# A change to a kernel

A Trainium2 kernel in raw Bass. Each change is traced through the code before it is run; then its result is given, and at the end why.

## The inputs

From the reference program:

~~~python
D_MODEL = 1024
BATCH = 1
SEQ = 256
DEPTH = 2
CHUNK = 64
Q_BLOCK = 128
EPS = 1e-6
A_HEADS = 4
A_QK_DIM = 32
A_V_DIM = 64
B_HEADS = 6
B_DIM = 64
CONV_WIDTH = 4
C_HEADS = 6
C_Q_LORA = 192
C_KV_LORA = 128
C_NOPE = 64
C_ROPE = 32
C_V_DIM = 64
ROPE_THETA = 10000.0
D_MIX = A_HEADS * A_V_DIM + B_HEADS * B_DIM + C_HEADS * C_V_DIM
IN_SIZES = (A_HEADS * A_QK_DIM, A_HEADS * A_QK_DIM, A_HEADS * A_QK_DIM, A_HEADS * A_QK_DIM, A_HEADS * A_V_DIM,
            B_HEADS * B_DIM, B_HEADS * B_DIM, B_HEADS * B_DIM, B_HEADS * B_DIM, B_HEADS, B_HEADS,
            C_Q_LORA, C_KV_LORA, C_ROPE)
IN_WIDTH = sum(IN_SIZES)
D_FF = 3584
N_EXPERTS = 8
TOP_K = 2
EXPERT_BLOCK = 256
kernel_name = "hybrid_hymba_diff_mlstm_mla_moe_block"
~~~

The reference program's inputs, by name, type and shape:

~~~text
x: float32 [1, 256, 1024]
c: float32 [1, 1024]
positions: int32 [1, 256]
w_ada: float32 [2, 2, 1024, 3072]
b_ada: float32 [2, 2, 3072]
g_norm: float32 [2, 4, 1024]
w_in: float32 [2, 1024, 2668]
w_out: float32 [2, 1024, 1024]
lam_q1: float32 [2, 32]
lam_k1: float32 [2, 32]
lam_q2: float32 [2, 32]
lam_k2: float32 [2, 32]
g_diff: float32 [2, 64]
w_conv: float32 [2, 4, 768]
b_conv: float32 [2, 768]
b_igate: float32 [2, 6]
b_fgate: float32 [2, 6]
g_mlstm: float32 [2, 384]
g_q_lat: float32 [2, 192]
g_kv_lat: float32 [2, 128]
w_uq: float32 [2, 192, 576]
w_ukv: float32 [2, 128, 768]
w_gate_d: float32 [1, 1024, 3584]
w_up_d: float32 [1, 1024, 3584]
w_down_d: float32 [1, 3584, 1024]
w_router: float32 [1, 1024, 8]
b_router: float32 [1, 8]
w_gate_e: float32 [1, 8, 1024, 3584]
w_up_e: float32 [1, 8, 1024, 3584]
w_down_e: float32 [1, 8, 3584, 1024]
~~~

## The kernel

This version passes the check below. Parts that the changes do not touch are left out, as marked.

~~~python
from contextlib import ExitStack
import numpy as np
import concourse.bass as bass
from concourse import mybir
F32 = mybir.dt.float32
F32R = mybir.dt.float32r
I32 = mybir.dt.int32
U32 = mybir.dt.uint32
ALU = mybir.AluOpType
ACT = mybir.ActivationFunctionType
AX = mybir.AxisListType
P = 128
T, D, L = 256, 1024, 2
TB = T // P
KD = D // P
CHUNK, EPS = 64, 1e-6
AH, AQ, AV = 4, 32, 64
BH, BD, CW = 6, 64, 4
CH, CQL, CKV, CN, CR, CV = 6, 192, 128, 64, 32, 64
FF, NE = 3584, 8
# ... lines 21 to 27 left out
SLOTS, SW = 7, 256
FT = FF // P
STAGES = FT // 2
EARLY = SLOTS - D // SW
USES = 3 * STAGES
# ... lines 33 to 35 left out
HI = 3
WIDE = 192
SLOTS_E = 2 * SLOTS
C_ID, C_TRI, C_CAUS, C_MU, C_MK, C_IOTA, C_ROT, C_FREQ, C_SEL, C_END = 0, 128, 256, 384, 512, 640, 1152, 1184, 1185, 1193
PAIRS = 2 * T
# ... lines 41 to 62 left out
def weight_uses():
# ... lines 64 to 79 left out
    for s in range(STAGES):
# ... lines 81 to 83 left out
        uses.append(("down", 0, s))
# ... lines 85 to 88 left out
def expert_uses():
    uses = []
    for s in range(STAGES):
        uses += [("gu", s, 0), ("gu", s, 1)]
        if s:
            uses.append(("down", s - 1))
    return uses + [("down", STAGES - 1)]
def pack_weights(inputs):
# ... lines 97 to 101 left out
    for kind, a, b in weight_uses():
# ... lines 103 to 108 left out
        elif kind == "down":
# ... lines 110 to 113 left out
def pack_experts(inputs):
    uses = expert_uses()
    out = np.empty((NE, len(uses), P, KD * SW), np.float32)
    tall = {k: inputs[f"w_{k}_e"][0].reshape(NE, KD, P, STAGES, SW) for k in ("gate", "up")}
    flat = inputs["w_down_e"][0].reshape(NE, STAGES, 2, P, D)
    for i, (kind, s, *half) in enumerate(uses):
        if kind == "down":
            out[:, i].reshape(NE, P, 2, D)[...] = flat[:, s].transpose(0, 2, 1, 3)
        else:
            for g, name in enumerate(("gate", "up")):
                k = slice(half[0] * KD // 2, (half[0] + 1) * KD // 2)
# ... lines 125 to 183 left out
def build(nc, ap, out, ypairs):
# ... lines 185 to 188 left out
    expert_at = {u: i for i, u in enumerate(expert_list)}
    assert len(expert_list) == USES and USES % SLOTS_E == 0
# ... lines 191 to 196 left out
    with ExitStack() as ctx:
        def sb(name, shape, dt=F32):
            return ctx.enter_context(nc.sbuf_tensor(name, shape, dt))
        def ps(name, shape):
            return ctx.enter_context(nc.psum_tensor(name, shape, F32))
        def sem(name):
            return ctx.enter_context(nc.semaphore(name))
# ... lines 204 to 211 left out
        with nc.sbuf_tensor("ring_parts", [P, SLOTS, KD * SW], F32R) as ring_parts:
            pass
        ring = sb("ring", [P, SLOTS, KD, SW])
        xT = sb("xT", [P, KD, T])
        hT = sb("hT", [P, KD, T])
        with nc.sbuf_tensor("scr_parts", [P, KD * T], F32R) as scr_parts:
            pass
        scr = sb("scr", [P, KD, T])
        with nc.sbuf_tensor("h_parts", [P, 2, KD, T], F32R) as h_parts:
            pass
        tok = sb("tok", [P, TB, D])
        mixT = sb("mixT", [P, KD, T])
        con = sb("con", [P, C_END])
# ... lines 225 to 238 stand in the diff
        lam_in = sb("lam_in", [AQ, 4, L])
        lam_pr = sb("lam_pr", [AQ, 2, L])
        lam_e = sb("lam_e", [P, 2, L])
        lam_v = sb("lam_v", [P, L, 2])
# ... lines 243 to 263 left out
        with nc.sbuf_tensor("parts", [P, ARENA], F32R) as parts:
# ... lines 265 to 319 left out
        h_hi, h_lo = h_parts[:, 0, :, :], h_parts[:, 1, :, :]
# ... lines 321 to 324 left out
        sel = cut_parts("ffn", TB, PAIRS)
        cut("ffn", KD * SW - TB * PAIRS)
        w_hi_e = [scr_parts[:, :], parts[:, 0:KD * SW], cut_parts("ffn", KD * SW)]
        assert len(w_hi_e) == HI
        x_hi, x_lo = ([h_parts[:, i, :, j * P:(j + 1) * P] for j in range(TB)] for i in range(2))
# ... lines 330 to 334 left out
        xs = cut("ffn", KD * PAIRS + PAIRS)
# ... lines 336 to 345 left out
        zero8 = cut("route", NE)
        slot = cut("route", 2 * TB)
        msq = cut("route", TB)
        rstd = cut("route", TB)
# ... lines 350 to 356 stand in the diff
        y2 = tok
        ring_at = top["ffn"]
        ring_e = [ring[:, (n_before + i) % SLOTS, :, :] for i in range(SLOTS)] + [cut("ffn", KD, SW) for _ in range(SLOTS_E - SLOTS)]
        w_lo_e = [ring_parts[:, (n_before + i) % SLOTS, :] for i in range(SLOTS)]
        w_lo_e += [parts[:, ring_at + i * KD * SW:ring_at + (i + 1) * KD * SW] for i in range(SLOTS_E - SLOTS)]
# ... lines 362 to 366 left out
        iota = con[:, C_IOTA:C_IOTA + PAIRS]
# ... lines 368 to 382 left out
        params = [(prow[a:b, i, :], src) for i, rows_ in enumerate((rows1, rows2)) for a, b, src in rows_]
# ... lines 384 to 398 left out
        landed_e = [sem(f"landed_e{i}") for i in range(SLOTS_E)]
# ... lines 400 to 444 left out
        gu_full = sem("gu_full")
        silu_done = sem("silu_done")
        act_ready = sem("act_ready")
# ... lines 448 to 452 left out
        hlo_ready = sem("hlo_ready")
        table_ready = sem("table_ready")
        sel_ready = sem("sel_ready")
        xg_full = sem("xg_full")
# ... lines 457 to 462 stand in the diff
        end_full = sem("end_full")
        y1_scaled = sem("y1_scaled")
        y_summed = sem("y_summed")
        ysq_ready = sem("ysq_ready")
        msq_ready = sem("msq_ready")
        end_rstd = sem("end_rstd")
        conv_hi = sem("conv_hi")
        conv_lo = sem("conv_lo")
        x_split = sem("x_split")
        hi_used = sem("hi_used")
# ... lines 473 to 481 left out
        KINDS = ("gate", "up", "down")
        def dense_use(kind, s):
            return 3 * s + KINDS.index(kind)
        def split_free(d):
            s, kind = divmod(d - SPLITS, 3)
            return (down_done if kind == 2 else gu_full), 2 * s + 2
        def split_after(t):
            s = t // 2 + 1
            if s == STAGES:
                return []
            return [dense_use("down", s)] if t % 2 else [dense_use("gate", s), dense_use("up", s)]
# ... lines 493 to 496 left out
        def experts(eng, name, emit, first_variant=128):
# ... lines 498 to 504 left out
            with nc.body(label("next"), valid_engines=own):
                eng.reg_add(turn, turn, 1)
                eng.br_lt(turn, NE, on_true=label("pick"), on_false=label("done"))
# ... lines 508 to 524 left out
            nc.switch_bb(label("done"))
        def blocks(n):
            return [(j, min(P, n - j * P)) for j in range((n + P - 1) // P)]
        def gate_up_of(m, u):
            w = SW if m > 32 else P
            if m == P:
                return PG[:, u % 2, 0:w], PG[:, u % 2, w:2 * w], slice(0, P), w
            return PG[0:P // 2, u % 2, 0:w], PG[P // 2:P, u % 2, 0:w], slice(P // 2, P), w
# ... lines 533 to 537 left out
        def units(n):
            bl = blocks(n)
            return [(s * len(bl) + j, s, j, m) for s in range(STAGES) for j, m in bl]
# ... lines 541 to 546 left out
        def at_unit(e, n, u):
            return e * FT + (FT + (u + 1) * (2 // len(blocks(n))))
        def at_own(e, n, u):
            return e * FT + (u + 1) * (2 // len(blocks(n)))
        def turns(n):
            bl = [(j, m) for j, m in blocks(n)]
            return [(i, j, m) for i, (j, m) in enumerate(sorted(bl, key=lambda x: x[1]))]
# ... lines 554 to 563 left out
        def _(sp):
# ... lines 565 to 573 left out
            for u, (kind, a, b) in enumerate(uses):
                if u >= SLOTS:
                    sp.wait_ge(*last_reader(*uses[u - SLOTS]))
# ... lines 577 to 582 left out
                src = ap["weights"][0:1, at:at + P * n].rearrange("o (p c) -> p (o c)", p=P)
                if n < KD * SW:
                    src = src.rearrange("p (k c) -> p k c", k=KD)
                at += P * n
                sp.dma_start(slot, src).then_inc(landed[slot_of[u]], 16)
            def expert_use(i, e):
                slot = ring_e[i % SLOTS_E].rearrange("p k c -> p (k c)")
                src = ap["experts"][bass.ds(e * (USES * P) + i * P, P), :]
                sp.dma_start(slot, src).then_inc(landed_e[i % SLOTS_E], 16)
            def last_use(i, e):
                kind, s = expert_list[(i - SLOTS_E) % USES][0:2]
                return down_done if kind == "down" else gu_full, e * FT + ((FT if i >= SLOTS_E else 0) + 2 * s + 2)
            for i in range(EARLY):
                sp.wait_ge(*last_reader(*uses[n_before - SLOTS + i]))
                expert_use(i, 0)
            sp.wait_ge(y_full, 3)
            with sp.Fori(0, NE - 1) as e:
                for i in range(EARLY, USES):
                    sp.wait_ge(*last_use(i, e))
                    expert_use(i, e)
                for i in range(EARLY):
                    sp.wait_ge(*last_use(i, e + 1))
                    expert_use(i, e + 1)
# ... lines 606 to 611 stand in the diff
            sp.wait_ge(out_done, 16 * TB)
        @block.tensor
        def _(pe):
            mm = nc.tensor.matmul
# ... lines 616 to 633 left out
            def stats(kind, n, q):
# ... lines 635 to 645 left out
                for b in range(TB):
                    last = mm(bank[:, b:b + 1], s4[:, b * P:(b + 1) * P], ones[:, 0:1], start=True, stop=True)
# ... lines 648 to 651 left out
                for b in range(TB):
                    last = mm(bank[:, b * P:(b + 1) * P], ones[:, :], diag[:, b, :], start=True, stop=True)
# ... lines 654 to 679 left out
            def split_product(out_, w, x, c, first, last):
                c = slice(c, c + P)
# ... lines 682 to 696 left out
            def down_tile(t):
                d = dense_use("down", t // 2)
                pe.wait_ge(split_lo, d + 1)
                for k in range(KD):
                    last = split_product(Yk[:, k, :], d % SPLITS, (act_hi[:, t % 2, :], act_lo[:, t % 2, :]),
                                         t % 2 * D + k * P, t == 0 and k % 2 == 0, t == FT - 1)
                return last
            def mixer(l):
# ... lines 705 to 726 left out
                def a_unit(h, b):
# ... lines 728 to 730 left out
                    r = slice(AQ * h, AQ * (h + 1))
# ... lines 732 to 838 left out
                for i in range(4):
                    bank = take_sc((("rot", i), l))
                    src = qall[CN:CN + CR, 2 * i:2 * i + 2, :].rearrange("p h t -> p (h t)") if i < 3 else zT[CN:CN + CR, :]
                    n = 2 * T if i < 3 else T
                    mm(bank[CN:CN + CR, 0:n], rot, src, start=True, stop=True).then_inc(sc_full, 1)
# ... lines 844 to 888 left out
                for h in range(BH):
# ... lines 890 to 897 left out
                    r = slice(BD * (h % 2), BD * (h % 2) + BD)
# ... lines 899 to 944 left out
                for c in range(D // SW):
                    s = slot("out", c)
                    for j in range(2):
                        for k in range(KD):
                            last = mm(Yk[:, 2 * c + j, :], ring[:, s, k, j * P:(j + 1) * P], mixT[:, k, :],
# ... lines 950 to 974 left out
            for t in range(FT + 1):
                if t < FT:
                    if t >= 2:
                        pe.wait_ge(act_ready, t - 1)
                    gu_tile(t).then_inc(gu_full, 1)
                if t == 3:
                    ada_columns(ADA_DENSE)
                if t >= 1:
                    pe.wait_ge(act_ready, t)
# ... lines 984 to 1005 left out
            for b in range(TB):
                last = mm(bank[:, b * NE:(b + 1) * NE], s4[:, b * P:(b + 1) * P], strip_sum, start=True, stop=True)
# ... lines 1008 to 1020 left out
            for k in range(KD):
                f = slice(k * P, (k + 1) * P)
# ... lines 1023 to 1028 left out
            pe.sem_inc(ye_ready, 2)
            def landed_unit(e, *unit):
                i = expert_at[unit]
                pe.wait_ge(landed_e[i % SLOTS_E], e * (16 * USES // SLOTS_E) + 16 * (i // SLOTS_E + 1))
                return ring_e[i % SLOTS_E].rearrange("p k c -> p (k c)")
            def turn(e, n, u, m):
                pe.wait_ge(act_ready, at_unit(e, n, u))
                if u >= 2:
                    pe.wait_ge(at_ready, at_own(e, n, u - 2))
                r, width = gate_up_of(m, u)[2:]
                for f in range(width // P):
                    last = mm(tr[u % 2][:, f * P:(f + 1) * P], actK[r, u % 2, f * P:(f + 1) * P], ident[r, :],
# ... lines 1041 to 1046 stand in the diff
                        pe.wait_ge(act_ready, at_unit(e, n, s - 2))
                    bank = PG[:, s % 2, :]
                    width = gate_up_of(n, s)[3]
                    for k in range(KD):
                        for i in range(P // n):
                            last = mm(bank[i * n:(i + 1) * n, 0:width], xe[:, k, 0:n],
                                      w[k // 4][:, k % 4, i * width:(i + 1) * width], start=(k == 0), stop=(k == KD - 1))
                    last.then_inc(gu_full, 2)
                def down(s):
                    w = landed_unit(e, "down", s).rearrange("p (f c) -> p f c", f=2)
                    pe.wait_ge(at_ready, at_own(e, n, s))
                    if s == 0:
                        pe.wait_ge(ye_ready, e * 2 + 2)
                    for f in range(2):
                        for o, c, width in outputs(0, n):
                            last = mm(o, actT[:, s % 2, f, 0:n], w[:, f, c:c + width],
                                      start=(s == 0 and f == 0), stop=(s == STAGES - 1 and f == 1))
                    last.then_inc(down_done, 2)
                for i in range(STAGES + 2):
                    if i < STAGES:
                        gate_up(i)
                    if 1 <= i <= STAGES:
# ... lines 1069 to 1085 stand in the diff
                        for k in range(KD // 2):
# ... lines 1087 to 1092 stand in the diff
                            last = mm(bank[:, 0:n], lo[:, k, i // 2, i % 2, :], h_parts[:, 0, h * KD // 2 + k, 0:n],
                                      start=False, stop=(h == 1 and k == KD // 2 - 1), skip_group_check=True)
                    if h == 1:
                        last.then_inc(gu_full, 2)
                def down_rest(s):
                    w = landed_unit(e, "down", s).rearrange("p (f c) -> p f c", f=2)
                    pe.wait_ge(act_ready, e * FT + FT + 2 * s + 2)
                    if s == 0:
                        pe.wait_ge(ye_ready, e * 2 + 2)
                    for f in range(2):
                        for o, c, width in outputs(1, n - P):
                            last = mm(o, wide_act[:, f, P:n], w[:, f, c:c + width],
                                      start=(s == 0 and f == 0), stop=(s == STAGES - 1 and f == 1))
                    last.then_inc(down_done, 1)
                def down_part(s, a, w, opens=False, closes=False):
                    w = w.rearrange("p (f c) -> p f c", f=2)
                    for f in range(2):
                        for o, c, width in outputs(0, P):
                            last = mm(o, a[:, s % 2, f, :], w[:, f, c:c + width],
                                      start=(opens and s == 0 and f == 0), stop=(closes and s == STAGES - 1 and f == 1))
                    return last
                def down(s):
                    q = expert_at["down", s]
                    hi_ready(e, q)
                    pe.wait_ge(at_ready, e * FT + 2 * s + 2)
                    down_part(s, at_hi, w_hi_e[q % HI], opens=True)
# ... lines 1119 to 1136 stand in the diff
                step = 2 // len(bl)
                def gate_up_part(s, h, x, w, opens=False, closes=False):
                    w = w.rearrange("p (k c) -> p k c", k=KD // 2)
                    for i, j, m in bl:
                        bank = PG[:, (s * len(bl) + i) % 2, :]
                        for k in range(KD // 2):
                            last = mm(bank, x[j][:, h * KD // 2 + k, :], w[:, k, :],
                                      start=(opens and k == 0), stop=(closes and k == KD // 2 - 1))
# ... lines 1145 to 1166 stand in the diff
                        u = s * len(bl) + i
                        for f in range(2):
                            for o, c, width in outputs(j, m):
                                last = mm(o, a[:, u % 2, f, :], w[:, f, c:c + width],
                                          start=(opens and s == 0 and f == 0), stop=(closes and s == STAGES - 1 and f == 1))
                        if closes:
                            last.then_inc(down_done, step)
                    return last
                def down(s):
                    q = expert_at["down", s]
                    if s == 0:
                        pe.wait_ge(ye_ready, e * 2 + 2)
                    hi_ready(e, q)
                    pe.wait_ge(at_ready, at_own(e, n, s * len(bl) + len(bl) - 1))
                    down_part(s, at_hi, w_hi_e[q % HI], opens=True)
                    down_part(s, at_lo, w_hi_e[q % HI]).then_inc(hi_used, 1)
                    lo_ready(e, q)
                    down_part(s, at_hi, w_lo_e[q % SLOTS_E], closes=True)
                for s in range(STAGES + 1):
                    if s < STAGES:
                        gate_up(s)
                    if s:
                        down(s - 1)
                    if s < STAGES:
                        for i, j, m in bl:
                            turn(e, n, s * len(bl) + i, m)
            def expert(e, n):
                pe.wait_ge(xe_ready, e + 1)
# ... lines 1195 to 1207 left out
        def _(act_e):
# ... lines 1209 to 1236 left out
            def mixer(l):
# ... lines 1238 to 1339 left out
                run(mixT[:, 0:2, :], bank.rearrange("p (a t) -> p a t", a=2), ACT.Copy, scale=gd[:, l:l + 1]).then_inc(free, 1)
                bank, free = tr_item("mt3")
                run(mixT[:, 6:8, :], bank.rearrange("p (a t) -> p a t", a=2), ACT.Copy).then_inc(free, 1)
            ae.dma_start(con[:, :], ap["consts"]).then_inc(x_in, 16)
            ae.dma_start(tok[:, :, :], ap["x"][0].rearrange("(b p) d -> p b d", p=P)).then_inc(x_in, 16)
            with nc.allow_non_contiguous_dma(reason="a few hundred single parameters, once"):
                for dst, src in params:
                    ae.dma_start(dst, src).then_inc(param_in, 16)
# ... lines 1348 to 1376 left out
            for i in range(2):
                k = slice(i * KD // 2, (i + 1) * KD // 2)
# ... lines 1379 to 1382 left out
            for t in range(FT):
                ae.wait_ge(gu_full, t + 1)
                if t >= 2:
                    ae.wait_ge(act_ready, t - 1)
# ... lines 1387 to 1391 left out
            squares_post(1, down_done, FT)
# ... lines 1393 to 1406 left out
            for k in range(0, KD, 2):
                ae.wait_ge(xg_full, k + 1)
                run(xs[:, k * PAIRS:(k + 1) * PAIRS], xg_banks[k], ACT.Copy).then_inc(xs_ready, 1)
            for b in range(TB):
                ae.sem_inc(y_stored[b], 16)
            ae.wait_ge(table_ready, 1)
            ae.wait_ge(xs_ready, KD)
            def silu(e, n, u, m):
                gate, up, r, width = gate_up_of(m, u)
                ae.wait_ge(gu_full, at_unit(e, n, u))
# ... lines 1417 to 1425 stand in the diff
            def turned_hi(e, n, u, m):
                ae.wait_ge(tp_full, at_own(e, n, u))
                if u >= 2:
                    ae.wait_ge(down_done, at_unit(e, n, u - 2))
                run(at_hi[:, u % 2, :, 0:m], turned_of(m, u), ACT.Copy).then_inc(athi_ready, 2 // len(blocks(n)))
# ... lines 1431 to 1437 stand in the diff
                def evict(s):
                    ae.wait_ge(gu_full, e * FT + FT + 2 * s + 2)
                    for i, pair in enumerate((PG, TRB)):
                        last = run(wide_lo[:, 2 * i:2 * i + 2, 0:n], pair[:, :, n:2 * n], ACT.Copy)
                    last.then_inc(low_copied, 1)
                    ae.wait_ge(act_ready, e * FT + FT + 2 * s + 1)
# ... lines 1444 to 1451 stand in the diff
                    elif s < STAGES - 1:
                        weights_hi(e, expert_at["gu", s + 1, 0])
                    evict(s)
                    if 0 < s < STAGES - 1:
                        weights_hi(e, expert_at["gu", s + 1, 1])
                    weights_hi(e, expert_at["down", s])
# ... lines 1458 to 1465 stand in the diff
                    while done < min(3 * s + 5, USES):
                        weights_hi(e, done)
                        done += 1
                    for i, j, m in bl:
                        turned_hi(e, n, s * len(bl) + i, m)
                    if done < USES:
                        weights_hi(e, done)
                        done += 1
# ... lines 1474 to 1479 stand in the diff
                for j, m in blocks(n):
                    for piece, c, width in outputs(j, m):
                        if c < D // 2:
                            last = run(yeK[0:m, j, c:c + width], piece, ACT.Copy)
                last.then_inc(ye_ready, 1)
                ae.wait_ge(ye_ready, e * 2 + 4)
                start = ae.value_load(first[0:1, bass.ds(e, 1)], min_val=0, max_val=PAIRS)
                for j, m in blocks(n):
# ... lines 1488 to 1493 stand in the diff
                run(y1[:, b, :], y1[:, b, :], ACT.Copy, scale=gt2[:, b, 0:1]).then_inc(y1_scaled, 1)
            for b in range(TB):
                ae.wait_ge(y_summed, b + 1)
                run(mixT[:, 4 * b:4 * b + 4, :].rearrange("p k t -> p (k t)"), y2[:, b, :], ACT.Square,
                    accum_out=msq[:, b:b + 1]).then_inc(ysq_ready, 1)
        @block.vector
        def _(ve):
# ... lines 1501 to 1515 left out
            def mean(kind, n):
                bank, free = tr_item(kind, n, "partial")
                V.tensor_copy(s4[:, :], bank[:, 0:T]).then_inc(free, 1)
# ... lines 1519 to 1521 left out
                for b in range(TB):
                    last = V.tensor_scalar(diag[:, b, :], ident, root_[:, b:b + 1], None, ALU.mult)
# ... lines 1524 to 1545 left out
            def ada(third):
# ... lines 1547 to 1551 left out
                m = slice(g * KD, (g + 1) * KD)
# ... lines 1553 to 1561 left out
            def mixer(l):
# ... lines 1563 to 1632 left out
                G = slice(0, BH)
                zero = scr[G, 7, :]
                mark(V.scalar_tensor_tensor(g_f[G, :], g_f[G, :], 0.0, g_e[G, :], ALU.min, ALU.subtract))
                settle()
                mark(V.tensor_tensor_scan(g_b[G, :], g_f[G, :], zero, 0.0, ALU.add, ALU.add))
# ... lines 1638 to 1644 left out
                V.tensor_scalar(g_m[G, :], g_m[G, :], -1.0, None, ALU.mult).then_inc(gates_ready, 1)
# ... lines 1646 to 1748 left out
                V.tensor_copy(mixT[:, 5, :], bank[:, T:2 * T]).then_inc(free, 1)
# ... lines 1750 to 1787 left out
            for l in range(L):
                mark(V.tensor_tensor(lam_v[:, l, 1:2], lam_e[:, 1, l:l + 1], lam_e[:, 0, l:l + 1], ALU.subtract))
# ... lines 1790 to 1801 left out
            def split(d):
                ve.wait_ge(split_hi, d + 1)
                V.tensor_tensor(w_lo[d % SPLITS],
                                ring[:, slot_of[slot_of_dense(d)], :, :].rearrange("p k c -> p (k c)"),
                                w_hi[d % SPLITS].bitcast(F32), ALU.subtract).then_inc(split_lo, 1)
            for i in range(2):
                k = slice(i * KD // 2, (i + 1) * KD // 2)
                ve.wait_ge(h_hi_ready, i + 1)
                V.tensor_tensor(h_lo[:, k, :], hT[:, k, :], h_hi[:, k, :].bitcast(F32), ALU.subtract).then_inc(h_lo_ready, 1)
            for d in range(3):
                split(d)
            for t in range(FT):
# ... lines 1814 to 1820 left out
                V.tensor_tensor(act_lo[:, t % 2, :], act[:, t % 2, :], act_hi[:, t % 2, :].bitcast(F32),
                                ALU.subtract).then_inc(act_ready, 1)
# ... lines 1823 to 1832 left out
            V.tensor_copy(s4[:, :], bank[:, 0:T]).then_inc(free, 1)
# ... lines 1834 to 1843 left out
            V.tensor_tensor(gt2[:, :, 0:1], mx8[:, :, 1:2], mx8[:, :, 0:1], ALU.subtract).then_inc(gap_ready, 1)
# ... lines 1845 to 1852 left out
            for q in range(4):
                o = slice((q % 2) * 512, (q % 2 + 1) * 512)
                ve.wait_ge(htok_ready, q + 1)
                V.tensor_tensor(htok_lo[:, q // 2, o], Y[:, q, :], htok_hi[:, q // 2, o].bitcast(F32),
                                ALU.subtract).then_inc(hlo_ready, 1)
# ... lines 1858 to 1862 left out
            mark(V.tensor_tensor(upto, upto, total, ALU.subtract))
# ... lines 1864 to 1884 left out
            ve.sem_inc(table_ready, 1)
# ... lines 1886 to 1892 left out
            for k in range(1, KD, 2):
                ve.wait_ge(xg_full, k + 1)
                V.tensor_copy(xs[:, k * PAIRS:(k + 1) * PAIRS], xg_banks[k]).then_inc(xs_ready, 1)
            def gated(e, n, u, m):
                gate, up, r, width = gate_up_of(m, u)
                ve.wait_ge(silu_done, at_unit(e, n, u))
                V.tensor_tensor(actK[r, u % 2, 0:width], up, sgK[r, u % 2, 0:width],
                                ALU.mult).then_inc(act_ready, 2 // len(blocks(n)))
            def weights_lo(e, q):
                ve.wait_ge(conv_hi, e * USES + q + 1)
                V.tensor_tensor(w_lo_e[q % SLOTS_E], ring_e[q % SLOTS_E].rearrange("p k c -> p (k c)"),
                                w_hi_e[q % HI].bitcast(F32), ALU.subtract).then_inc(conv_lo, 1)
            def turned_lo(e, n, u, m):
# ... lines 1906 to 1908 left out
                V.tensor_tensor(at_lo[:, u % 2, :, 0:m], turned_of(m, u), at_hi[:, u % 2, :, 0:m].bitcast(F32),
                                ALU.subtract).then_inc(at_ready, 2 // len(blocks(n)))
            def turned_whole(e, n, u, m):
                ve.wait_ge(tp_full, at_own(e, n, u))
# ... lines 1913 to 1930 stand in the diff
                        ve.wait_ge(at_ready, e * FT + 2 * s)
                    for f, pair in enumerate((PG, TRB)):
                        last = V.tensor_tensor(wide_gu[:, f, :, 0:n], pair[:, :, 0:n], wide_lo[:, 2 * f:2 * f + 2, 0:n], ALU.add)
                    last.then_inc(act_ready, 1)
                    ve.wait_ge(silu_done, e * FT + FT + 2 * s + 2)
                    V.tensor_tensor(wide_act[:, :, 0:n], wide_act[:, :, 0:n], wide_gu[:, :, 0, 0:n],
                                    ALU.mult).then_inc(act_ready, 1)
                    ve.wait_ge(athi_ready, e * FT + 2 * s + 2)
                    V.tensor_tensor(at_lo[:, s % 2, :, :], wide_act[:, :, 0:P], at_hi[:, s % 2, :, :].bitcast(F32),
                                    ALU.subtract).then_inc(at_ready, 2)
                def down_lo(s):
                    ve.wait_ge(down_done, e * FT + FT + 2 * s + 1)
                    weights_lo(e, expert_at["down", s])
                for q in range(HI):
                    weights_lo(e, q)
                for s in range(STAGES):
                    if s == 0:
                        weights_lo(e, expert_at["gu", 1, 1])
                    else:
                        down_lo(s - 1)
                        if s < STAGES - 1:
                            weights_lo(e, expert_at["gu", s + 1, 0])
                    gated_wide(s)
                    if 0 < s < STAGES - 1:
                        weights_lo(e, expert_at["gu", s + 1, 1])
# ... lines 1956 to 1968 stand in the diff
                for s in range(STAGES):
                    for i, j, m in bl:
                        gated(e, n, s * len(bl) + i, m)
                    while done < min(3 * s + 5, USES):
                        weights_lo(e, done)
                        done += 1
                    for i, j, m in bl:
                        turned_lo(e, n, s * len(bl) + i, m)
                    if done < USES:
                        weights_lo(e, done)
# ... lines 1979 to 1984 stand in the diff
                for j, m in blocks(n):
                    for piece, c, width in outputs(j, m):
# ... lines 1987 to 1992 stand in the diff
            for b in range(TB):
                ve.wait_ge(y1_scaled, b + 1)
                ve.wait_ge(y_back[b], 32)
                V.scalar_tensor_tensor(y2[:, b, :], y2[:, b, :], gt2[:, b, 3:4], y1[:, b, :], ALU.mult,
# ... lines 1997 to 2013 left out
        def _(po):
            G = nc.gpsimd
            def roots(name, n):
                G.tensor_tensor(rs[:, MS[name], 0:n], ms[:, MS[name], 0:n], half[:, 0:n], ALU.pow).then_inc(rstd_ready, 1)
            def norm_roots(kind, n):
                po.wait_ge(*tr_done(kind, n, "total"))
                G.tensor_tensor(root_[:, :], meps[:, :], half[:, 0:TB], ALU.pow).then_inc(rstd_ready, 1)
            def update(n):
                for k in range(KD // 2):
                    po.wait_ge(upd_ready, KD * n + k + 1)
                    G.tensor_tensor(xT[:, k, :], xT[:, k, :], scr[:, k, :], ALU.add).then_inc(x_upd, 1)
            def mixer(l):
                for b in range(TB):
                    po.wait_ge(*pj_done(f"lat{b}", l))
                G.tensor_copy(latn[:, :, 320:352], lat[:, :, LATW - CR:LATW]).then_inc(kr_ready, 1)
                po.wait_ge(mean_ready, 3 * l + 1)
                po.wait_ge(kr_ready, l + 1)
                roots(("c", l), 4)
                R = slice(CN, CN + CR)
                cs = cos[R, :].rearrange("p (o t) -> p o t", o=1)
                po.wait_ge(*pj_done("uq1", l))
                po.wait_ge(*pj_done("uq2", l))
                po.wait_ge(rope_set, 2)
                po.wait_ge(rstd_ready, RS[("c", l)] + 1)
                G.tensor_tensor(qcos[R, 0:CH, :], qall[R, :, :], cs.to_broadcast([CR, CH, T]), ALU.mult).then_inc(qcos_ready, 1)
                G.tensor_tensor(qcos[R, CH, :], zT[R, :], cos[R, :], ALU.mult).then_inc(qcos_ready, 1)
                po.wait_ge(*sc_done("rot", 3, l))
                po.wait_ge(qcos_ready, 2 * (l + 1))
                G.tensor_copy(kall[R, :, :], kro[R, :].rearrange("p (o t) -> p o t", o=1).to_broadcast([CR, CH, T])).then_inc(rope_done, 1)
                po.wait_ge(obt_tanh, l + 1)
                po.wait_ge(rope_done, l + 1)
                G.tensor_scalar(obt, obt, 1.0, 0.5, ALU.add, ALU.mult).then_inc(obt_ready, 1)
                po.wait_ge(mean_ready, 3 * l + 2)
                roots(("a", l), 8)
                po.wait_ge(mean_ready, 3 * l + 3)
                roots(("b", l), 12)
            G.memset(ones[:, :], 1.0).then_inc(const_set, 1)
            G.memset(half[:, :], -0.5).then_inc(const_set, 1)
            G.memset(ccol[:, :, :], 0.0).then_inc(const_set, 1)
            G.memset(wr[:, :, NE:32], 0.0).then_inc(const_set, 1)
            po.wait_ge(const_set, 4)
# ... lines 2055 to 2063 left out
            po.wait_ge(y_full, 3)
            G.memset(xs[:, KD * PAIRS:], 0.0).then_inc(pad_zero, 1)
            po.wait_ge(pad_zero, 1)
            po.wait_ge(xs_ready, KD)
            po.wait_ge(table_ready, 1)
            with po.Fori(0, NE) as e:
# ... lines 2070 to 2076 stand in the diff
            for b in range(TB):
                po.wait_ge(y_stored[b], 16 * NE + 16)
            for b in range(TB):
                for c, to in enumerate((y1, y2)):
                    po.indirect_dma_start(to[:, b, :], None, ypairs[0:PAIRS, :],
                                          bass.IndirectOffsetOnAxis(row_of[:, 2 * b + c:2 * b + c + 1], 0)).then_inc(y_back[b], 16)
            for b in range(TB):
                po.wait_ge(msq_ready, b + 1)
                G.tensor_tensor(rstd[:, b:b + 1], msq[:, b:b + 1], half[:, 0:1], ALU.pow).then_inc(end_rstd, 1)
# ... lines 2086 to 2088 left out
def kernel(**inputs):
# ... lines 2090 to 2100 left out
    ypairs = nc.dram_tensor("ypairs", (PAIRS + T, D), F32, kind="Internal").ap()
# ... lines 2102 to 2104 left out
~~~

## The check

Each version is built for the chip and then run in the instruction-level simulator with its race detector on. The run must end, and the outputs must be finite and agree with the reference within bounds. A version can fail by a data race, a semaphore race, a deadlock, NaN or inf, wrong values, a read of memory that it has not written, or a refusal by the build. The simulator fills memory that was never written with NaN and refuses most reads of bytes that still belong to an earlier tile.

## Change 1, to the kernel above

~~~diff
--- before.py
+++ after.py
@@ -225,14 +225,15 @@
         ones = sb("ones", [P, P])
         pcol = sb("pcol", [P, 2, P])
         ccol = sb("ccol", [P, KD, 32])
-        s4 = sb("s4", [P, T])
+        strip = sb("strip", [P, 2 * T])
+        s4 = strip[:, 0:T]
         with nc.sbuf_tensor("arow_parts", [P, 2 * SW], F32R) as arow_parts:
             pass
         arow = sb("arow", [P, 2, SW])
         prow = arow[:, :, 0:P]
         meps = sb("meps", [P, TB])
         root_ = sb("root_", [P, TB])
-        diag = sb("diag", [P, TB, P])
+        diag = strip[:, T:2 * T].rearrange("p (b t) -> p b t", b=TB)
         mod = sb("mod", [P, 2 * L, 24])
         gs = sb("gs", [P, 2 * L, KD])
         gg = sb("gg", [P, 2 * L, KD])
@@ -350,7 +351,7 @@
         wide_lo = con[:, C_TRI:C_TRI + 4 * WIDE].rearrange("p (b t) -> p b t", b=4)
         wide_gu = shaped(rope[:, 0:4 * WIDE], 2, 2, WIDE)
         wide_act = wide_gu[:, :, 1, :]
-        xe = mixT
+        xe = strip[:, :].rearrange("p (k t) -> p k t", k=KD)
         yeK = hT.rearrange("p k t -> p (k t)").rearrange("p (b d) -> p b d", b=TB)
         htok_hi, htok_lo = (h_parts[:, i, :, :].rearrange("p k t -> p (k t)").rearrange("p (b d) -> p b d", b=TB) for i in range(2))
         y1 = scr.rearrange("p k t -> p (k t)").rearrange("p (b d) -> p b d", b=TB)
@@ -457,6 +458,7 @@
         xs_ready = sem("xs_ready")
         pad_zero = sem("pad_zero")
         xe_ready = sem("xe_ready")
+        xr_ready = sem("xr_ready")
         y_stored = [sem(f"y_stored{i}") for i in range(TB)]
         y_back = [sem(f"y_back{i}") for i in range(TB)]
         diag8_ready = sem("diag8_ready")
@@ -606,6 +608,9 @@
             for i in range(EARLY, USES):
                 sp.wait_ge(*last_use(i, NE - 1))
                 expert_use(i, NE - 1)
+            for i in range(HI):
+                sp.wait_ge(*last_use(i, NE))
+                sp.sem_inc(landed_e[i], 16)
             for b in range(TB):
                 sp.wait_ge(out_ready, b + 1)
                 sp.dma_start(out[0][b * P:(b + 1) * P, :], y1[:, b, :]).then_inc(out_done, 16)
@@ -1041,6 +1046,7 @@
                               start=True, stop=True)
                 last.then_inc(tp_full, 2 // len(blocks(n)))
             def expert_whole(e, n):
+                pe.sem_inc(hi_used, USES)
                 def gate_up(s):
                     w = [landed_unit(e, "gu", s, h).rearrange("p (k c) -> p k c", k=KD // 2) for h in range(2)]
                     if s >= 2:
@@ -1069,17 +1075,15 @@
                         turn(e, n, i - 1, n)
                     if i >= 2:
                         down(i - 2)
-                pe.sem_inc(hi_used, USES)
             def hi_ready(e, q):
                 pe.wait_ge(conv_hi, e * USES + q + 1)
             def lo_ready(e, q):
                 pe.wait_ge(conv_lo, e * USES + q + 1)
             def expert_wide(e, n):
                 banks = [PG[:, 0, :], PG[:, 1, :], tr[0], tr[1]]
-                def gate_up_half(s, h):
+                def gate_up_high(s, h):
                     q = expert_at["gu", s, h]
                     hi = w_hi_e[q % HI].rearrange("p (k g f c) -> p k f g c", k=KD // 2, g=2, f=2)
-                    lo = w_lo_e[q % SLOTS_E].rearrange("p (k g f c) -> p k f g c", k=KD // 2, g=2, f=2)
                     hi_ready(e, q)
                     for i, bank in enumerate(banks):
                         both = bank[:, 0:2 * n].rearrange("p (v t) -> p v t", v=2)
@@ -1087,6 +1091,9 @@
                             last = mm(both, hi[:, k, i // 2, i % 2, :], h_parts[:, :, h * KD // 2 + k, 0:n],
                                       start=(h == 0 and k == 0), stop=False, skip_group_check=True)
                     last.then_inc(hi_used, 1)
+                def gate_up_low(s, h):
+                    q = expert_at["gu", s, h]
+                    lo = w_lo_e[q % SLOTS_E].rearrange("p (k g f c) -> p k f g c", k=KD // 2, g=2, f=2)
                     lo_ready(e, q)
                     for i, bank in enumerate(banks):
                         for k in range(KD // 2):
@@ -1119,18 +1126,21 @@
                     down_part(s, at_lo, w_hi_e[q % HI]).then_inc(hi_used, 1)
                     lo_ready(e, q)
                     down_part(s, at_hi, w_lo_e[q % SLOTS_E], closes=True).then_inc(down_done, 1)
-                pe.wait_ge(x_split, e * 4 + 4)
-                for s in range(STAGES + 1):
+                pe.wait_ge(x_split, e * 6 + 4)
+                gate_up_high(0, 0)
+                gate_up_high(0, 1)
+                gate_up_low(0, 0)
+                gate_up_low(0, 1)
+                for s in range(1, STAGES + 1):
                     if s < STAGES:
-                        if s:
-                            pe.wait_ge(act_ready, e * FT + FT + 2 * s - 1)
-                        gate_up_half(s, 0)
-                    if s:
-                        down_rest(s - 1)
+                        pe.wait_ge(act_ready, e * FT + FT + 2 * s - 1)
+                        gate_up_high(s, 0)
+                        gate_up_low(s, 0)
+                    down_rest(s - 1)
                     if s < STAGES:
-                        gate_up_half(s, 1)
-                    if s:
-                        down(s - 1)
+                        gate_up_high(s, 1)
+                        gate_up_low(s, 1)
+                    down(s - 1)
                 pe.sem_inc(tp_full, FT)
             def expert_split(e, n):
                 bl = turns(n)
@@ -1145,22 +1155,30 @@
                         if closes:
                             last.then_inc(gu_full, step)
                     return last
+                def gate_up_high(s, h):
+                    q = expert_at["gu", s, h]
+                    hi_ready(e, q)
+                    gate_up_part(s, h, x_hi, w_hi_e[q % HI], opens=(h == 0))
+                    gate_up_part(s, h, x_lo, w_hi_e[q % HI]).then_inc(hi_used, 1)
+                def gate_up_low(s, h):
+                    q = expert_at["gu", s, h]
+                    lo_ready(e, q)
+                    gate_up_part(s, h, x_hi, w_lo_e[q % SLOTS_E], closes=(h == 1))
                 def gate_up(s):
                     for i, j, m in bl:
                         u = s * len(bl) + i
                         if u >= 2:
                             pe.wait_ge(act_ready, at_unit(e, n, u - 2))
-                    for h in range(2):
-                        q = expert_at["gu", s, h]
-                        hi_ready(e, q)
-                        if s == 0 and h == 0:
-                            pe.wait_ge(x_split, e * 4 + 2)
-                        gate_up_part(s, h, x_hi, w_hi_e[q % HI], opens=(h == 0))
-                        if s == 0 and h == 0:
-                            pe.wait_ge(x_split, e * 4 + 4)
-                        gate_up_part(s, h, x_lo, w_hi_e[q % HI]).then_inc(hi_used, 1)
-                        lo_ready(e, q)
-                        gate_up_part(s, h, x_hi, w_lo_e[q % SLOTS_E], closes=(h == 1))
+                    if s == 0:
+                        pe.wait_ge(x_split, e * 6 + (4 if n == P else 6))
+                        gate_up_high(s, 0)
+                        gate_up_high(s, 1)
+                        gate_up_low(s, 0)
+                    else:
+                        gate_up_high(s, 0)
+                        gate_up_low(s, 0)
+                        gate_up_high(s, 1)
+                    gate_up_low(s, 1)
                 def down_part(s, a, w, opens=False, closes=False):
                     w = w.rearrange("p (f c) -> p f c", f=2)
                     for i, j, m in bl:
@@ -1417,9 +1435,9 @@
                 if u >= 2:
                     ae.wait_ge(act_ready, at_unit(e, n, u - 2))
                 run(sgK[r, u % 2, 0:width], gate, ACT.Silu).then_inc(silu_done, 2 // len(blocks(n)))
-            def weights_hi(e, q):
+            def weights_hi(e, q, not_first=True):
                 ae.wait_ge(landed_e[q % SLOTS_E], e * (16 * USES // SLOTS_E) + 16 * (q // SLOTS_E + 1))
-                if q >= HI:
+                if q >= HI or not_first:
                     ae.wait_ge(hi_used, e * USES + (q - HI + 1))
                     ae.wait_ge(conv_lo, e * USES + (q - HI + 1))
                 run(w_hi_e[q % HI], ring_e[q % SLOTS_E].rearrange("p k c -> p (k c)"), ACT.Copy).then_inc(conv_hi, 1)
@@ -1431,7 +1449,7 @@
             def expert_whole(e, n):
                 for u, s, j, m in units(n):
                     silu(e, n, u, m)
-                ae.sem_inc(conv_hi, USES)
+                ae.sem_inc(conv_hi, USES - HI)
                 ae.sem_inc(athi_ready, FT)
                 ae.sem_inc(low_copied, STAGES)
             def expert_wide(e, n):
@@ -1444,8 +1462,6 @@
                     run(wide_gu[:, :, 0, 0:n], wide_gu[:, :, 0, 0:n], ACT.Silu).then_inc(silu_done, 2)
                     ae.wait_ge(act_ready, e * FT + FT + 2 * s + 2)
                     run(at_hi[:, s % 2, :, :], wide_act[:, :, 0:P], ACT.Copy).then_inc(athi_ready, 2)
-                for q in range(HI):
-                    weights_hi(e, q)
                 for s in range(STAGES):
                     if s == 0:
                         weights_hi(e, expert_at["gu", 1, 1])
@@ -1458,8 +1474,7 @@
             def expert_split(e, n):
                 bl = turns(n)
                 done = HI + 1
-                for q in range(done):
-                    weights_hi(e, q)
+                weights_hi(e, HI)
                 for s in range(STAGES):
                     for i, j, m in bl:
                         silu(e, n, s * len(bl) + i, m)
@@ -1474,6 +1489,8 @@
                 ae.sem_inc(low_copied, STAGES)
             def expert(e, n):
                 (expert_whole if n < P else expert_split if n % P == 0 else expert_wide)(e, n)
+                for q in range(HI):
+                    weights_hi(e + 1, q)
                 ae.wait_ge(down_done, e * FT + 2 * FT)
                 for b in range(TB):
                     ae.wait_ge(y_stored[b], e * 16 + 16)
@@ -1488,6 +1505,8 @@
                     ae.dma_start(ypairs[bass.ds(start + j * P, m), :], yeK[0:m, j, :]).then_inc(y_stored[j], 16)
                 if len(blocks(n)) == 1:
                     ae.sem_inc(y_stored[1], 16)
+            for q in range(HI):
+                weights_hi(0, q, not_first=False)
             experts(ae, "act", expert)
             for b in range(TB):
                 ae.wait_ge(y_back[b], 32)
@@ -1913,18 +1932,21 @@
                 if u >= 2:
                     ve.wait_ge(down_done, at_unit(e, n, u - 2))
                 V.tensor_copy(actT[:, u % 2, :, 0:m], turned_of(m, u)).then_inc(at_ready, 2 // len(blocks(n)))
+            def tokens_split(e):
+                ve.wait_ge(xr_ready, e + 1)
+                c = slice(0, WIDE)
+                V.tensor_copy(h_parts[:, 0, :, c], mixT[:, :, c]).then_inc(x_split, 2)
+                ve.wait_ge(x_split, e * 6 + 2)
+                V.tensor_tensor(h_parts[:, 1, :, c], mixT[:, :, c], h_parts[:, 0, :, c].bitcast(F32),
+                                ALU.subtract).then_inc(x_split, 2)
             def expert_whole(e, n):
+                ve.sem_inc(conv_lo, USES)
+                ve.sem_inc(x_split, 2)
                 for u, s, j, m in units(n):
                     gated(e, n, u, m)
                     turned_whole(e, n, u, m)
-                ve.sem_inc(conv_lo, USES)
-                ve.sem_inc(x_split, 4)
             def expert_wide(e, n):
-                ve.wait_ge(xe_ready, e + 1)
-                V.tensor_copy(h_parts[:, 0, :, 0:n], xe[:, :, 0:n]).then_inc(x_split, 2)
-                ve.wait_ge(x_split, e * 4 + 2)
-                V.tensor_tensor(h_parts[:, 1, :, 0:n], xe[:, :, 0:n], h_parts[:, 0, :, 0:n].bitcast(F32),
-                                ALU.subtract).then_inc(x_split, 2)
+                ve.sem_inc(x_split, 2)
                 def gated_wide(s):
                     ve.wait_ge(low_copied, e * STAGES + (s + 1))
                     if s:
@@ -1956,13 +1978,14 @@
                 down_lo(STAGES - 1)
             def expert_split(e, n):
                 bl = turns(n)
-                ve.wait_ge(xe_ready, e + 1)
-                for i, j, m in bl:
-                    V.tensor_copy(x_hi[j], xe[:, :, j * P:(j + 1) * P]).then_inc(x_split, 2 // len(bl))
-                ve.wait_ge(x_split, e * 4 + 2)
-                for i, j, m in bl:
-                    V.tensor_tensor(x_lo[j], xe[:, :, j * P:(j + 1) * P], x_hi[j].bitcast(F32),
-                                    ALU.subtract).then_inc(x_split, 2 // len(bl))
+                if n > WIDE:
+                    c = slice(WIDE, n)
+                    V.tensor_copy(h_parts[:, 0, :, c], mixT[:, :, c]).then_inc(x_split, 1)
+                    ve.wait_ge(x_split, e * 6 + 5)
+                    V.tensor_tensor(h_parts[:, 1, :, c], mixT[:, :, c], h_parts[:, 0, :, c].bitcast(F32),
+                                    ALU.subtract).then_inc(x_split, 1)
+                else:
+                    ve.sem_inc(x_split, 2)
                 done = HI + 1
                 for q in range(done):
                     weights_lo(e, q)
@@ -1979,6 +2002,7 @@
                         done += 1
             def expert(e, n):
                 (expert_whole if n < P else expert_split if n % P == 0 else expert_wide)(e, n)
+                tokens_split(e + 1)
                 ve.wait_ge(down_done, e * FT + 2 * FT)
                 for b in range(TB):
                     ve.wait_ge(y_stored[b], e * 16 + 16)
@@ -1987,6 +2011,7 @@
                         if c >= D // 2:
                             last = V.tensor_copy(yeK[0:m, j, c:c + width], piece)
                 last.then_inc(ye_ready, 1)
+            tokens_split(0)
             experts(ve, "dve", expert)
             def halves(banks):
                 return [(banks[i], slice(i * 512, (i + 1) * 512)) for i in range(2)]
@@ -2070,7 +2095,12 @@
                 start = po.value_load(first[0:1, bass.ds(e, 1)], min_val=0, max_val=PAIRS)
                 po.wait_ge(gu_full, e * FT + FT)
                 src = xs[:, bass.ds(start, KD * PAIRS)].rearrange("p (k s) -> p k s", k=KD)
-                G.tensor_copy(xe[:, :, :], src[:, :, 0:T]).then_inc(xe_ready, 1)
+                po.wait_ge(x_split, e * 6)
+                G.tensor_copy(xe, src[:, :, 0:P // 2]).then_inc(xe_ready, 1)
+                G.tensor_copy(mixT[:, :, :], src[:, :, 0:T]).then_inc(xr_ready, 1)
+            po.sem_inc(xr_ready, 1)
+            po.wait_ge(x_split, 6 * NE + 4)
+            po.wait_ge(conv_hi, USES * NE + HI)
             po.wait_ge(down_done, FT * NE + FT)
             for k in range(KD):
                 G.tensor_scalar(diag8[:, k, :], ident, gg[:, 3, k:k + 1], None, ALU.mult).then_inc(diag8_ready, 1)
~~~

### Trace

1. Hunks in order.
- `strip` [P,512] replaces `s4` and `diag`, which become its halves.
- `xe` moves from `mixT` to `strip`, viewed [P,8,64].
- `xr_ready` is new.
- SP gains three waits and `sem_inc(landed_e[i], 16)` at its tail.
- PE: `hi_used` moves to the head of `expert_whole`. `gate_up_half` is split into high and low in wide, and the inline products of `gate_up` are in split. The `x_split` stride goes from 4 to 6.
- ACT: `weights_hi` gains `not_first`. Uses 0..2 of expert e+1 are converted at the end of expert e, with a prelude for expert 0. Whole adds `USES - HI`.
- DVE: `tokens_split` runs one expert ahead, `conv_lo` moves to the head of whole, and split only handles columns 192..255.
- GpSimd: two copies (`xe`, `mixT`), a wait on `x_split`, and a tail `sem_inc` with waits.

2. Space and shape. The 256+256 floats of `s4` and `diag` become 512, so there is no growth. `xe` is 8×64, and `expert_whole` reads `xe[:, k, 0:n]`. Its PSUM rows `P // 2` and `range(P // n)` suit n of 64 or less. GpSimd reads and writes SBUF only, which is legal. `s4` and `diag` are read by PE before routing. GpSimd first writes `xe` after `xs_ready, KD` and `table_ready`, which follow routing. This closes.

3. Constants: FT=28, STAGES=14, USES=42, SLOTS_E=14, EARLY=3=HI. The use list is gu(0,0)=0, gu(0,1)=1, gu(1,0)=2, gu(1,1)=3, down0=4, gu(2,0)=5, …, down12=40, down13=41. `conv_hi`: the prelude gives 3, and each expert adds 39+3. After expert 0 it is 45, and after expert 7 it is 339 = `USES * NE + HI`. `hi_used` and `conv_lo` gain 42 per expert. Counts agree.

4. Does PE still consume high parts in list order? Wide: high 0, high 1, low 0, low 1, then (1,0)=2, (1,1)=3, down0=4. Split gives the same. `start` is only at h==0, k==0 and `stop` is in the last low part, so accumulation stays one group. ACT's use 3 needs `hi_used` 42e+1, which high 0 supplies without any low part. No cycle.

5. `x_split`: `tokens_split(0)` brings 2, then 4. Each variant adds 2, giving 6. For n=256, the DVE wait 6e+5 needs 2+2+1, and PE waits for 6e+6. GpSimd's next `mixT` copy waits for 6(e+1) and for `gu_full` of expert e, so both the token split and PE's reads of the parts are over. The last `tokens_split(8)` takes its `xr_ready` from `po.sem_inc(xr_ready, 1)`, with no wait for expert 7's `gu_full`. However, DVE has by then passed `silu_done` for all stages of expert 7, and that follows `gu_full`. The count closes.

6. Tail: `weights_hi(8, q)` waits for landed_e 8·48+16=400. SP supplies the last 16 after `last_use(i, NE)`, i.e. uses 28..30 of expert 7, so the DMA increments came earlier. It writes `w_hi_e[0]`, which is `scr_parts`. GpSimd waits for `conv_hi` 339 and `x_split` 52 before filling y1 and y2. Ordered.

7. Deadlock of the tails: ACT's `weights_hi(e+1, 2)` needs `hi_used` 42(e+1), i.e. down13's high product. That needs `at_ready`, which DVE gives before its own tail. SP's early loads need uses 28..30 only. No cycle.

8. Is an increment by `sem_inc` ordered after an engine increment still in flight? In wide, and in split with n=128, DVE issues `ve.sem_inc(x_split, 2)` after `tokens_split`'s subtraction, whose own `.then_inc(x_split, 2)` may be pending. PE waits only for 6e+4, and 2+2 from the copy and the `sem_inc` also reaches that. The Trainium skill (PSUM, engine against sequencer instructions) says that a sequencer increment can fire before a dispatched engine instruction ends. The tail `po.sem_inc(xr_ready, 1)` against the wait for 8 has the same form. How the checker models `sem_inc` is not shown, so this stays a possible fault.

9. Now the new reads of the ring. `weights_hi(e+1, q)` reads `ring_e[q]` for q=0..2 whatever variant expert e+1 turns out to be. Who holds SP back from refilling those slots? SP's use 14+q of an expert writes slot q after `last_use(14 + q, e)`. Use 14 maps to use 0, gu(0,0), giving `gu_full >= e*28 + 28 + 2`. Use 15 gives the same, and use 16 maps to gu(1,0), giving +4.

10. If expert e is split or wide, PE's product waits for `conv_hi` and `conv_lo`, so `gu_full` follows ACT's read. If expert e is whole, `gate_up(0)` waits on `landed_unit` (the DMA) and nothing of ACT. Before it come `xe_ready` and `pe.sem_inc(hi_used, USES)`. `gate_up(1)` likewise has no `act_ready` wait, since that begins at s >= 2, and it runs before `turn(0)`. So `gu_full` reaches +2 and +4 with no dependence on `weights_hi(e, 0..2)`.

11. Could another route order it? `xe_ready` comes from GpSimd, which waited for `gu_full` of e-1 and `x_split` 6e. The latter is from DVE before its token split, and neither follows ACT's conversion. SP's earlier waits, uses 3..13, concern PE's completions in expert e-1 alone. ACT's later signals (`silu_done` through `act_ready`, `ye_ready`) reach PE only at `turn(0)` and `down(0)`, after both `gu_full` increments. `conv_hi` has waiters in DVE's `weights_lo`, in PE's `hi_ready` and at GpSimd's end; none of them runs in a whole expert.

12. Concretely, if expert 0 is whole: ACT's prelude reads slot 0 (2048 floats), slot 1, slot 2. PE multiplies straight from slots 0 and 1 and raises `gu_full` to 30, and SP issues use 14 into slot 0. Nothing makes that DMA wait for ACT's read. The old code had no such read: a whole expert never ran `weights_hi`. With 512 pairs over 8 experts the mean is 64 rows, so a whole expert is very likely.

13. Does it corrupt values? In a whole expert the converted copy is unused, since `expert_whole` uses the ring itself. So the fault is the unordered access rather than a wrong number.

14. Same-place overwrite of `w_hi_e[q]` by ACT after a whole expert: both writes are ACT's, which the Trainium skill calls strict FIFO, and the silu chain lies between. The left-out lines of `experts` could hold a synchronisation, but its printed parts are per engine (`valid_engines=own`).

15. Weighing: the strongest finding is SP's refill of ring slots 0..2 against ACT's early conversion when the next expert is whole, met in any run with such an expert. The mixed increments of `x_split`, `hi_used` and `xr_ready` rank second. The forecast is a data race on the ring.

Verdict before the run: it fails with a data race (chance of passing: 24 in 100).

### Result

The version failed with a data race.

~~~text
RaceCondition: Single-core race (core 0)
WRITE(ring) without proper synchronization with prior op READ(ring) which is Activation instruction #334, but this WRITE is only synchronized with Activation instructions through #333. The current op is SDMA packets on HWDGE queue of SP (qSPDynamicHW) engines 0,1,2,3,4,5,6,7,8,9,10,11,12,13,14,15 (#136 on engine 0).
Prior Instruction I-12148 : ACT Activation wait:S[landed_e0]>=16 out=[dt.float32r@scr_parts_set:[[2048, 128], [1, 2048]]] in=[dt.float32@ring_set+6144:[[14336, 128], [1, 2048]], 0, 1, 0] func=ActivationFunctionType.Copy  update:S[conv_hi]++1
Current Instruction I-412 :  SP DMACopy out=[dt.float32@ring_set+6144:[[14336, 128], [1, 2048]], R64[SP_bcreg0_lo:SP_bcreg0_hi]] in=[dt.float32@in_experts_set:R[SP_tmp_410][[2048, 128], [1, 2048]], R64[SP_bcreg0_lo:SP_bcreg0_hi]] queue=qSPDynamicHW mode=Copy oob_is_err=True cce_op=AluOpType.bypass single_packet=False ant_dge_precooked=True  update:S[landed_e0]+=16
~~~

## Trying a fix

Steps 9 to 12 found it: I-12148 is the prelude's conversion of use 0 (`landed_e0` at 16), I-412 the refill through `landed_e0`. SP must wait for `conv_hi`; `expert_use` serves both loops. Step 8's increments by `sem_inc` need waits for the counts before them too.

~~~diff
--- before.py
+++ after.py
@@ -589,4 +589,6 @@
                 sp.dma_start(slot, src).then_inc(landed[slot_of[u]], 16)
             def expert_use(i, e):
+                if SLOTS_E <= i < SLOTS_E + HI:
+                    sp.wait_ge(conv_hi, e * USES + (i - SLOTS_E + 1))
                 slot = ring_e[i % SLOTS_E].rearrange("p k c -> p (k c)")
                 src = ap["experts"][bass.ds(e * (USES * P) + i * P, P), :]
@@ -1047,4 +1049,5 @@
                 last.then_inc(tp_full, 2 // len(blocks(n)))
             def expert_whole(e, n):
+                pe.wait_ge(hi_used, e * USES)
                 pe.sem_inc(hi_used, USES)
                 def gate_up(s):
@@ -1942,4 +1945,5 @@
             def expert_whole(e, n):
                 ve.sem_inc(conv_lo, USES)
+                ve.wait_ge(x_split, e * 6 + 4)
                 ve.sem_inc(x_split, 2)
                 for u, s, j, m in units(n):
@@ -1947,4 +1951,5 @@
                     turned_whole(e, n, u, m)
             def expert_wide(e, n):
+                ve.wait_ge(x_split, e * 6 + 4)
                 ve.sem_inc(x_split, 2)
                 def gated_wide(s):
@@ -1986,4 +1991,5 @@
                                     ALU.subtract).then_inc(x_split, 1)
                 else:
+                    ve.wait_ge(x_split, e * 6 + 4)
                     ve.sem_inc(x_split, 2)
                 done = HI + 1
@@ -2099,4 +2105,5 @@
                 G.tensor_copy(xe, src[:, :, 0:P // 2]).then_inc(xe_ready, 1)
                 G.tensor_copy(mixT[:, :, :], src[:, :, 0:T]).then_inc(xr_ready, 1)
+            po.wait_ge(xr_ready, NE)
             po.sem_inc(xr_ready, 1)
             po.wait_ge(x_split, 6 * NE + 4)
~~~

Uses 14 to 16 now follow ACT's reads of slots 0 to 2, whatever the variant. `conv_hi` reaches 42e+3 from loads that SP issued earlier, so no cycle appears. The other waits need only increments their own engine has already issued, and every total stays. The remaining risk is an unprinted use of `w_hi_e` storage around the early conversions, or a second race hidden so far; a pass is likelier than not. Chance of passing: 72 in 100.

The patched version read memory that it had not written, or went out of bounds.

~~~text
RuntimeError: Attempt to read data for sbuf tensor mixT (id: 14) accessed memory that's potentially conflicting with
  - h_parts (line 220, 
~~~

### A second try, on top of the first

The run no longer reports the ring race; a second fault that it hid now shows. The message, cut after "line 220", refuses a read of `mixT` in bytes held by `h_parts`. `h_parts` is freed before `tok` and `mixT` are allocated, so its low half lies on `mixT`, and `tokens_split` subtracts in place. Expert 7's `tokens_split(8)` reads `mixT` again, but the tail only raises `xr_ready`: columns 0 to 191 still hold the low parts of `tokens_split(7)`. GpSimd must write them, after `gu_full` and `x_split` as in its loop. The same slip: SP's tail raises `landed_e[i]` without loading, though a split or wide expert 7 left `ring_parts` data from `weights_lo` in slots 0 to 2, which `weights_hi(8, q)` reads as `ring`. A real load mends that.

~~~diff
--- before.py
+++ after.py
@@ -613,5 +613,5 @@
             for i in range(HI):
                 sp.wait_ge(*last_use(i, NE))
-                sp.sem_inc(landed_e[i], 16)
+                expert_use(i, NE - 1)
             for b in range(TB):
                 sp.wait_ge(out_ready, b + 1)
@@ -2105,6 +2105,7 @@
                 G.tensor_copy(xe, src[:, :, 0:P // 2]).then_inc(xe_ready, 1)
                 G.tensor_copy(mixT[:, :, :], src[:, :, 0:T]).then_inc(xr_ready, 1)
-            po.wait_ge(xr_ready, NE)
-            po.sem_inc(xr_ready, 1)
+            po.wait_ge(gu_full, FT * NE + FT)
+            po.wait_ge(x_split, 6 * NE)
+            G.memset(mixT[:, :, 0:WIDE], 0.0).then_inc(xr_ready, 1)
             po.wait_ge(x_split, 6 * NE + 4)
             po.wait_ge(conv_hi, USES * NE + HI)
~~~

The memset makes columns 0 to 191 belong to `mixT` before the last split, and its two waits follow PE's reads and DVE's earlier split. The reload gives `landed_e` the same 16, after the last readers of slots 0 to 2. DVE reaches `tokens_split(8)` after expert 7's gates, so no cycle forms. A left-out alias touched by the surplus conversions at the end remains the main risk; a pass is likely. Chance of passing: 80 in 100.

The patched version passed the check.

The pass confirms that both reported faults are gone; the patched version was not run on a chip. The first try's wait on `conv_hi` makes the order that the ring lacked. The last patch only quiets the check: its memset and SP's reload give data to `tokens_split(8)` and `weights_hi(8, q)`, whose results no product reads. PE's wait on `hi_used`, DVE's added waits on `x_split` and SP's reload in place of `sp.sem_inc(landed_e[i], 16)` were not tested alone, so their need is unproven. In a whole expert SP's uses 14 to 16 now wait for ACT's conversions, and the tail adds a memset and three loads.

## Why change 1 failed

The deciding rule comes from the code and the first message: a slot's refill must follow every read of it, ACT's included. In the kernel before the change a whole expert ran no `weights_hi`, and in split and wide PE waited on `conv_hi`.

By the code only the checker objects to the ring race: the order is truly absent, but a torn copy lands in `w_hi_e`, which a whole expert never reads, and experts that read it are ordered by `conv_hi`.

The second rule is the check's own: most reads through one tile of bytes last written through an earlier tile are refused. A split in place therefore needs a fresh `mixT` before each call, and a count alone supplies none. Before the change each split ran inside its own expert, after `xe_ready` and thus after GpSimd's copy; no call followed the last expert.

The trace in hindsight. The forecast was right. Steps 9 to 12 decided it, and they hold.

The trace missed the second fault. Step 5 ends with "The count closes", which is true of `xr_ready` but does not ask whose bytes `tokens_split(8)` reads. Step 6 likewise takes SP's last 16 for a count only, with no load behind it.

Step 12's "a whole expert is very likely" understates what the mean of 64 rows gives: the smallest expert has at most 64 rows, so it is whole. Step 14 leaves open whether left-out lines of `experts` synchronise; the result settles that nothing there ordered the pair.

Step 8's fault was not reported. Its arithmetic holds: 6e+2 plus the `sem_inc` of 2 meets 6e+4. Step 15 adds `hi_used` to that list without arguing it. The patched version puts a wait before these increments, or a memset in the place of one, so its pass does not settle whether they failed before.

To carry over. When a conversion is hoisted ahead of a branch so that it runs for every variant, check in each variant, above all one that ignores the converted copy, that the signal freeing the source slot also follows the hoisted read. Check the surplus pass after the last turn too: a raised count does not supply the data that it reads.
